# A change to a kernel

A Trainium2 kernel in Tile for eight cores. Each change is traced through the code before it is run; then its result is given, and at the end why.

## The inputs

From the reference program:

~~~python
D_MODEL = 1024
BATCH = 1
SEQ = 512
DEPTH = 1
MIX_WIDTH = D_MODEL
ATTN_WIDTH = D_MODEL // 2
HGRN_WIDTH = MIX_WIDTH - ATTN_WIDTH
DIFF_HEADS = 4
DIFF_VDIM = ATTN_WIDTH // DIFF_HEADS
DIFF_QK = DIFF_VDIM // 2
Q_BLOCK = 128
HGRN_HEADS = 4
HGRN_DIM = HGRN_WIDTH // HGRN_HEADS
HGRN_CHUNK = 64
PEER_HEADS = 8
N_KEYS = 128
N_EXPERTS = N_KEYS * N_KEYS
PEER_TOPK = 16
PEER_QDIM = 256
PEER_QHALF = PEER_QDIM // 2
PEER_TOKEN_BLOCK = 128
N_MOD = 6
EPS = 1e-6
SPLIT_SIZES = [DIFF_HEADS * 2 * DIFF_QK, DIFF_HEADS * 2 * DIFF_QK, ATTN_WIDTH,
               HGRN_WIDTH, HGRN_WIDTH, HGRN_WIDTH, HGRN_WIDTH]
IN_COLS = sum(SPLIT_SIZES)
SPLIT_POINTS = [int(v) for v in np.cumsum(SPLIT_SIZES)[:-1]]
kernel_name = "hybrid_diffattn_hgrn2_peer_block"
_drawn_inputs = setup_float32
def setup_float32(seed: int = 0) -> dict:
    key = jax.random.key(0)
    ks = jax.random.split(key, 20)
    f32 = jnp.float32
    D = D_MODEL
    nrm = lambda k, shp, s: jax.random.normal(k, shp, f32) * s
    gain = lambda k, shp: 1.0 + 0.02 * jax.random.normal(k, shp, f32)
    return {
        "x": nrm(ks[0], (BATCH, SEQ, D), 1.0),
        "c": nrm(ks[1], (BATCH, D), 1.0),
        "w_ada": nrm(ks[2], (DEPTH, D, N_MOD * D), 0.5 * D ** -0.5),
        "b_ada": nrm(ks[3], (DEPTH, N_MOD * D), 0.02),
        "g_pre_mix": gain(ks[4], (DEPTH, D)),
        "g_post_mix": gain(ks[5], (DEPTH, D)),
        "g_pre_ffn": gain(ks[6], (DEPTH, D)),
        "g_post_ffn": gain(ks[7], (DEPTH, D)),
        "w_in": nrm(ks[8], (DEPTH, D, IN_COLS), D ** -0.5),
        "lam_qk": nrm(ks[9], (DEPTH, 4, DIFF_QK), 0.1),
        "g_diff_sub": gain(ks[10], (DEPTH, DIFF_VDIM)),
        "lb_theta": nrm(ks[11], (DEPTH + 1, HGRN_WIDTH), 0.1),
        "g_hgrn_out": gain(ks[12], (DEPTH, HGRN_DIM)),
        "w_out": nrm(ks[13], (DEPTH, MIX_WIDTH, D), MIX_WIDTH ** -0.5),
        "w_pq": nrm(ks[14], (DEPTH, D, PEER_HEADS * PEER_QDIM), D ** -0.5),
        "sub_keys": nrm(ks[15], (DEPTH, PEER_HEADS, 2, N_KEYS, PEER_QHALF), PEER_QHALF ** -0.5),
        "expert_u": nrm(ks[16], (DEPTH, N_EXPERTS, D), D ** -0.5),
        "expert_v": nrm(ks[17], (DEPTH, N_EXPERTS, D), D ** -0.5),
    }
def setup_float32(seed=0):
    import zlib
    import numpy as np
    out = dict(_drawn_inputs(seed))
    spreads = {}
    factors = {'g_post_ffn': 8.0, 'lam_qk': 3.484, 'lb_theta': 4.566, 'g_hgrn_out': 3.08}
    for name, (base, spread) in spreads.items():
        noise = np.random.default_rng([zlib.crc32(name.encode()), seed]).standard_normal(out[name].shape)
        drawn = base * np.exp(spread * noise) if base else spread * noise
        out[name] = __import__('jax').numpy.asarray(drawn.astype(out[name].dtype))
    for name, factor in factors.items():
        out[name] = (out[name] * factor).astype(out[name].dtype)
    return out
def setup_inputs():
    return {k: jnp.asarray(v).astype(jnp.bfloat16) for k, v in setup_float32(0).items()}
~~~

## The kernel

This version passes the check below. Parts that the changes do not touch are left out, as marked.

~~~python
import contextlib
import ml_dtypes
import numpy as np
import concourse.bass as bass
import concourse.tile as tile
from concourse import mybir
from concourse.kernels.custom_comms.mesh import tile_mesh_einops_device
F32 = mybir.dt.float32
BF = mybir.dt.bfloat16
U32 = mybir.dt.uint32
U8 = mybir.dt.uint8
F16 = mybir.dt.float16
F32R = mybir.dt.float32r
ET = mybir.EngineType
ACTF = mybir.ActivationFunctionType
ALU = mybir.AluOpType
AX = mybir.AxisListType
GRP = [list(range(8))]
ALL = ("core_a", "core_b", "hbm")
LNEXP = "natural_log_exp_and_others"
EPS = 1e-6
def input_shard_spec():
    return {
        "c": (None, ALL),
        "w_ada": (None, ALL, None),
        "lb_theta": (None, ("core_b", "hbm")),
        "expert_u": (None, ALL, None),
        "expert_v": (None, ALL, None),
    }
def _consts():
    p = np.arange(128)
    ident = np.eye(128, dtype=np.float32)
    iota = np.broadcast_to(np.arange(128, dtype=np.float32), (128, 128))
    causal = np.where(p[None, :] > p[:, None], np.float32(-1e30), np.float32(0))
    blk = (p[:, None] // 8 == p[None, :] // 8).astype(np.float32)
    s, t = (p % 32)[:, None], np.arange(32)[None, :]
    diag = (s == t).astype(np.float32)
    masks = [((s // (2 * m) == t // (2 * m)) & ((s // m) % 2 == 0) & ((t // m) % 2 == 1)).astype(np.float32) for m in (1, 2, 4, 8, 16)]
    return np.concatenate([ident, iota, causal, blk, diag] + masks, axis=1).astype(ml_dtypes.bfloat16)
def kernel(tc, ins, outs):
    nc = tc.nc
    V, S, G, T = nc.vector, nc.scalar, nc.gpsimd, nc.tensor
    PS = bass.MemoryType.PSUM
    out = outs[0]
    def mm(o, l, r, start, stop, **kw):
        T.matmul(o, lhsT=l, rhs=r, start=start, stop=stop, **kw)
    def tt(eng, o, a, b, op):
        eng.tensor_tensor(out=o, in0=a, in1=b, op=op)
    def ts(eng, o, i, s1, op0, s2=None, op1=None):
        kw = {} if op1 is None else {"op1": op1}
        eng.tensor_scalar(out=o, in0=i, scalar1=s1, scalar2=s2, op0=op0, **kw)
    def act(o, i, f, **kw):
        S.activation(out=o, in_=i, func=f, **kw)
    def cp(eng, o, i):
        if eng is S:
            S.activation(out=o, in_=i, func=ACTF.Copy)
        else:
            eng.tensor_copy(out=o, in_=i)
    MUL, ADD, SUB = ALU.mult, ALU.add, ALU.subtract
    pid_sp = nc.sync.partition_id()
    pid = nc.partition_id()
    pid4 = pid // 4
    with contextlib.ExitStack() as es:
        cst = es.enter_context(tc.tile_pool(name="cst", bufs=1))
        psp = es.enter_context(tc.tile_pool(name="psp", bufs=1, space=PS))
        banks = [psp.tile([128, 512], F32, name=f"bk{i}") for i in range(8)]
        def bk(i):
            return banks[i][:]
        def bkb(i):
            return banks[i][:].bitcast(BF)
        es.enter_context(tc.manual_schedule(engines={ET.PE, ET.Activation, ET.DVE, ET.SP}))
        ctab = nc.inline_tensor(_consts(), name="ctab")
        cbf = cst.tile([128, 704], BF, name="cbf")
        identb = cbf[:, 0:128]
        iotab = cbf[:, 128:256]
        causb = cbf[:, 256:384]
        identf = cst.tile([128, 128], F32, name="identf")
        blkones = cst.tile([128, 128], F32, name="blkones")
        lmask = cst.tile([128, 5, 32], U8, name="lmask")
        onesr = cst.tile([128, 128], F32R, name="onesr")
        onesf = cst.tile([128, 128], F32, name="onesf")
        epsb = cst.tile([128, 1], F32, name="epsb")
        mhalf = cst.tile([128, 4], F32, name="mhalf")
        vecs = cst.tile([128, 84], F32, name="vecs")
        mod = cst.tile([128, 48], F32, name="mod")
        A1 = cst.tile([128, 8], F32, name="A1")
        G1 = cst.tile([128, 8], F32, name="G1")
        A2 = cst.tile([128, 8], F32, name="A2")
        G2 = cst.tile([128, 8], F32, name="G2")
        lam = cst.tile([128, 1], F32, name="lam")
        lbc = cst.tile([128, 5], F32, name="lbc")
        UT = cst.tile([128, 8, 2048], BF, name="UT")
        keyT = cst.tile([128, 16, 128], BF, name="keyT")
        xoT = cst.tile([128, 8, 64], F32, name="xoT")
        x1T = cst.tile([128, 8, 64], F32, name="x1T")
        qhl = cst.tile([128, 16, 2, 64], BF, name="qhl")
        h2hl = cst.tile([128, 2, 8, 64], BF, name="h2hl")
        h2all = cst.tile([128, 8, 8, 64], BF, name="h2all")
        x1t = cst.tile([128, 4, 128], F32, name="x1t")
        G2t = cst.tile([128, 128], F32, name="G2t")
        wout = cst.tile([128, 8, 1024], BF, name="wout")
        wpq = cst.tile([128, 8, 2048], BF, name="wpq")
        tm = cst.tile([128, 5, 128], F32, name="tm")
# ... lines 104 to 106 left out
        V.tensor_copy(out=onesr[:], in_=onesf[:])
        with contextlib.ExitStack() as ea:
            pa = ea.enter_context(tc.tile_pool(name="pa", bufs=1))
            wz = pa.tile([128, 128], BF, name="wz")
            G.memset(wz[:], 0.0)
            cc = pa.tile([128, 1], BF, name="cc")
            wada = pa.tile([128, 6144], BF, name="wada")
            xt = pa.tile([128, 4, 1024], BF, name="xt")
            rows = pa.tile([84, 128], BF, name="rows")
            lqb = pa.tile([128, 4, 64], BF, name="lqb")
            win = pa.tile([128, 8, 4, 128], BF, name="win")
            xo = pa.tile([64, 1024], BF, name="xo")
            keys = pa.tile([128, 16, 128], BF, name="keys")
            mp_a = pa.tile([128, 16], F32, name="mp_a")
            mp_b = pa.tile([128, 32], F32, name="mp_b")
            cs = pa.tile([128, 8, 64], F16, name="cs")
            cr = pa.tile([128, 8, 64], F16, name="cr")
# ... lines 124 to 127 left out
            for i in range(2):
                dma(out=wada[:, 1024 * i:1024 * i + 1024], in_=ins["w_ada"][0, :, 1024 * i:1024 * i + 1024])
            for i in range(4):
                (dma2 if i % 2 else dma)(out=xt[:, i, :], in_=ins["x"][0, i * 128:(i + 1) * 128, :])
            col0 = (pid_sp % 4) * 128 + (pid_sp // 4) * 1536
            def load_win(j):
                dma(out=win[:, :, j, :], in_=ins["w_in"][0, :, bass.ds(col0 + j * 512, 128)].rearrange("(k p) c -> p k c", p=128))
# ... lines 135 to 142 left out
            cf = pa.tile([128, 4], F32, name="cf")
            chl = pa.tile([128, 2], BF, name="chl")
# ... lines 145 to 151 left out
            def modcols(ps, lo, js):
                for j in js:
                    mm(ps[:, j, :], wada[:, (lo + j) * 128:(lo + j + 1) * 128], chl[:], True, True)
            def modsum(mr, lo, n):
                V.tensor_reduce(out=mod[:, lo:lo + n], in_=mr[:].rearrange("p r f -> p f r"), axis=AX.X, op=ADD)
                tt(V, mod[:, lo:lo + n], mod[:, lo:lo + n], vecs[:, lo:lo + n], ADD)
            def warm(n):
                for _ in range(n):
                    mm(bk(7)[:, 384:512], wz[:], wz[:], True, True)
# ... lines 161 to 165 left out
            mr_a = pa.tile([128, 8, 16], F32, name="mr_a")
            tile_mesh_einops_device(tc, mr_a[:], mp_a[:], repeat="R P F -> S P R F", replica_groups=GRP)
            uq = [pa.tile([128, 2, 1024], BF, name="uq", bufs=4) for _ in range(8)]
            def load_u(i):
                dma(out=uq[i][:], in_=ins["expert_u"][0, 256 * i:256 * i + 256, :].rearrange("(b p) d -> p b d", p=128))
# ... lines 171 to 177 left out
            for i in range(2):
                dma(out=wout[:, 4 * i:4 * i + 4, :], in_=ins["w_out"][0, 512 * i:512 * i + 512, :].rearrange("(k p) d -> p k d", p=128))
            def load_pq(i):
                dma(out=wpq[:, :, 512 * i:512 * i + 512], in_=ins["w_pq"][0, :, 512 * i:512 * i + 512].rearrange("(k p) d -> p k d", p=128))
            dma(out=keys[:], in_=ins["sub_keys"][0, :, :, :, :].rearrange("h j n d -> n (h j) d"))
            dma(out=xo[:], in_=ins["x"][0, bass.ds(pid_sp * 64, 64), :])
            load_pq(0)
            ssq = pa.tile([128, 4], F32, name="ssq")
            rst = pa.tile([128, 4], F32, name="rst")
            sqj = pa.tile([128, 1024], BF, name="sqj")
            dgh = pa.tile([128, 4, 128], BF, name="dgh")
            dgl = pa.tile([128, 4, 128], BF, name="dgl")
            sqv = pa.tile([128, 1024], BF, name="sqv")
# ... lines 191 to 197 left out
            for i in range(4):
                ts(V, dgh[:, i, :], identf[:], rst[:, i:i + 1], MUL)
            for i in range(4):
                V.scalar_tensor_tensor(out=dgl[:, i, :], in0=identf[:], scalar=rst[:, i:i + 1], in1=dgh[:, i, :], op0=MUL, op1=SUB)
# ... lines 202 to 204 left out
            XB = (0, 1, 2, 3, 6, 7, 0, 1)
            def xtr(k, i):
                o = bk(XB[k])[:, i * 128:(i + 1) * 128]
                mm(o, xt[:, i, k * 128:(k + 1) * 128], dgh[:, i, :], True, False)
                mm(o, xt[:, i, k * 128:(k + 1) * 128], dgl[:, i, :], False, True)
# ... lines 210 to 214 left out
            hh = pa.tile([128, 8, 512], F16, name="hh")
# ... lines 216 to 225 left out
            for k in range(8):
                mm(bk(7), win[:, k, 3, :], hh[:, k, :], k == 0, k == 7)
            for i in range(4):
                for k in range(8):
                    mm(bk(6)[:, i * 128:(i + 1) * 128], hh[:, k, i * 128:(i + 1) * 128], win[:, k, 2, :], k == 0, k == 7)
            lqp = pa.tile([128, 2, 64], F32, name="lqp")
            lqs = pa.tile([128, 2], F32, name="lqs")
# ... lines 233 to 250 left out
            gate = pa.tile([128, 512], F32, name="gate")
            vv = pa.tile([128, 4, 128], F32, name="vv")
            def utr(e, bank, eng):
                up = bkb(bank).rearrange("p (a b) -> p a b", b=128)
                for k in range(8):
                    T.transpose(up[:, k, :], uq[e // 2][:, e % 2, k * 128:(k + 1) * 128], identb)
                cp(eng, UT[:, :, e * 128:(e + 1) * 128], up)
            xf32 = xt[:].rearrange("p a b -> p (a b)").bitcast(F32)
            hf32 = hh[:].rearrange("p a b -> p (a b)").bitcast(F32)
            with tc.If(pid4 < 1) as cmp:
                with contextlib.ExitStack() as e3:
                    sa = e3.enter_context(tc.tile_pool(name="sa", bufs=2))
                    sb1 = e3.enter_context(tc.tile_pool(name="sb1", bufs=1))
                    kT = sb1.tile([128, 512], F32, name="kT")
                    qT = sb1.tile([128, 512], F32, name="qT")
                    V.tensor_copy(out=kT[:], in_=bk(5))
                    cp(S, qT[:], bk(4))
                    aT = sb1.tile([128, 4, 512], F32, name="aT")
                    eo = sb1.tile([128, 1024], F32, name="eo")
                    def scores(q):
                        nk = (q + 1) * 128
                        for j in range(2):
                            s = bk(2 * (q % 2) + j)
                            l = qT[64 * j:64 * j + 64, q * 128:nk]
                            if q:
                                mm(s[:, :nk - 128], l, kT[64 * j:64 * j + 64, :nk - 128], True, True)
                            mm(s[:, nk - 128:nk], l, kT[64 * j:64 * j + 64, nk - 128:nk], True, False)
                            mm(s[:, nk - 128:nk], identb, causb, False, True)
                    def soft_a(q):
                        nk = (q + 1) * 128
                        st = sa.tile([128, 8], F32, name="st")
                        e = (eo[:] if q % 2 else xf32[:, 0:1024]).rearrange("p (a b) -> p a b", a=2)
                        for j in range(2):
                            s = bk(2 * (q % 2) + j)
                            V.tensor_reduce(out=st[:, j:j + 1], in_=s[:, :nk], axis=AX.X, op=ALU.max)
                            ts(V, st[:, 2 + j:3 + j], st[:, j:j + 1], -0.125, MUL)
                            act(e[:, j, :nk], s[:, :nk], ACTF.Exp, scale=0.125, bias=st[:, 2 + j:3 + j], accum_out=st[:, 4 + j:5 + j])
                        return st, e
                    def soft_b(q, st, e):
                        nk = (q + 1) * 128
                        V.reciprocal(out=st[:, 6:8], in_=st[:, 4:6])
                        tt(V, st[:, 7:8], st[:, 7:8], lam[:], MUL)
                        ts(V, e[:, 0, :nk], e[:, 0, :nk], st[:, 6:7], MUL)
                        V.scalar_tensor_tensor(out=e[:, 1, :nk], in0=e[:, 1, :nk], scalar=st[:, 7:8], in1=e[:, 0, :nk], op0=MUL, op1=ADD)
                    def atrans(q, e):
                        tp = bk(4 + q % 2).rearrange("p (a b) -> p a b", b=128)
                        for k in range(q + 1):
                            T.transpose(tp[:, k, :], e[:, 1, k * 128:(k + 1) * 128], identf[:])
                        cp(S, aT[:, 0:q + 1, q * 128:(q + 1) * 128], tp[:, 0:q + 1, :])
                    scores(0)
                    scores(1)
                    cp(S, vv[:].rearrange("p a b -> p (a b)"), bk(6))
                    V.tensor_copy(out=gate[:], in_=onesf[:, 0:1].to_broadcast([128, 512]))
                    ts(V, gate[:], gate[:], vecs[:, 82:83], MUL, 0.8, MUL)
                    psB = bk(7)[:, 0:64].rearrange("p (a b) -> p a b", b=2)
                    modcols(psB, 16, range(0, 32))
                    se = [soft_a(0)]
                    V.tensor_reduce(out=mp_b[:], in_=psB, axis=AX.X, op=ADD)
                    for q in range(4):
                        if q < 3:
                            se.append(soft_a(q + 1))
                        soft_b(q, *se[q])
                        utr(2 * q, 6, V)
                        utr(2 * q + 1, 7, S)
                        atrans(q, se[q][1])
                        if q + 2 < 4:
                            scores(q + 2)
                    for i in range(4):
                        for k in range(i + 1):
                            mm(bk(0)[:, i * 128:(i + 1) * 128], vv[:, k, :], aT[:, k, i * 128:(i + 1) * 128], k == 0, k == i)
            with cmp.Else():
                with contextlib.ExitStack() as e3:
                    sb1 = e3.enter_context(tc.tile_pool(name="sh", bufs=1))
                    def ht(nm, n=512):
                        return sb1.tile([128, n], F32, name=nm)
                    th, fT, tq, tg, gg = (ht(n) for n in ("th", "fT", "tq", "tg", "gg"))
                    QA = [ht(f"QA{h}", 256) for h in range(2)]
                    KB = [ht(f"KB{h}", 256) for h in range(2)]
# ... lines 329 to 332 left out
                    H = [slice(0, 256), slice(256, 512)]
                    act(th[:], bk(5), ACTF.Tanh, scale=0.5)
# ... lines 335 to 352 left out
                    def upd(m, hf, last=False):
                        nb = 128 // m
                        qv = QA[hf][:].rearrange("p (n two m) -> p n two m", two=2, m=m)
                        kv = KB[hf][:].rearrange("p (n two m) -> p n two m", two=2, m=m)
                        tv = Ts[m][:].rearrange("p (h n two) -> p h n two", h=2, two=2)[:, hf]
                        tt(V, qv[:, :, 1, :], qv[:, :, 1, :], tv[:, :, 0:1].to_broadcast([128, nb, m]), MUL)
                        tt(V, kv[:, :, 0, :], kv[:, :, 0, :], tv[:, :, 1:2].to_broadcast([128, nb, m]), MUL)
                    def diagmm(bank, hf, rhs):
                        o = bk(bank)[:, 0:64].rearrange("p (i t) -> p i t", t=32)
                        for i in range(2):
                            for j in range(4):
                                sl = slice(i * 128 + 32 * j, i * 128 + 32 * j + 32)
                                mm(o[32 * j:32 * j + 32, i, :], KB[hf][:, sl], rhs[:, sl], True, True, tile_position=(0, 32 * j))
                        return o
                    psB = bk(5)[:, 64:128].rearrange("p (a b) -> p a b", b=2)
                    filler = [lambda e=e: utr(e, 6 + e % 2, S) for e in range(8)]
                    def fill(n=1):
                        for _ in range(n):
                            if filler:
                                filler.pop(0)()
                    def sdv(hf):
                        return Sd[hf][:].rearrange("p (a b) -> p a b", a=2)
# ... lines 375 to 377 left out
                    for lev in range(5):
# ... lines 379 to 387 left out
                        fill()
# ... lines 389 to 422 left out
                    fill(20)
                    for i in range(4):
                        for k in range(i + 1):
                            mm(bk(0)[:, i * 128:(i + 1) * 128], vv[:, k, :], So[:, k, i * 128:(i + 1) * 128], k == 0, k == i)
            S.preload_act_table_set(LNEXP)
            sq = pa.tile([128, 512], F32R, name="sq")
            rs = hf32[:, 0:512]
            go = hf32[:, 512:1024]
            for h in range(2):
                sl = slice(256 * h, 256 * h + 256)
                act(sq[:, sl], bk(0)[:, sl], ACTF.Square)
                tt(V, go[:, sl], gate[:, sl], bk(0)[:, sl], MUL)
                mm(bk(1 + h)[:, 0:256], onesr[:], sq[:, sl], True, True)
            for h in range(2):
                sl = slice(256 * h, 256 * h + 256)
                act(rs[:, sl], bk(1 + h)[:, 0:256], ACTF.Ln, scale=1.0 / 128, bias=epsb[:])
# ... lines 439 to 441 left out
            mr_b = pa.tile([128, 8, 32], F32, name="mr_b")
            tile_mesh_einops_device(tc, mr_b[:], mp_b[:], repeat="R P F -> S P R F", replica_groups=GRP, stream="b")
            V.tensor_copy(out=wpq[0:1, 0, 512:513], in_=cs[0:1, 0, 0:1])
            for i in range(4, 8):
                load_u(i)
            for i in range(1, 4):
                load_pq(i)
# ... lines 449 to 457 left out
            modsum(mr_b, 16, 32)
# ... lines 459 to 465 left out
            sq2 = pa.tile([128, 8, 64], F32R, name="sq2")
            r2 = pa.tile([128, 64], F32, name="r2")
            r3 = pa.tile([128, 64], F32, name="r3")
            t1 = hf32[:, 1024:1536].rearrange("p (a b) -> p a b", b=64)
            def bc8(a):
                return a.unsqueeze(2).to_broadcast([128, 8, 64])
            def colnorm(src, bank, r):
                mm(bk(bank), onesr[:], sq2[:].rearrange("p a b -> p (a b)"), True, True)
                V.tensor_reduce(out=r[:], in_=bk(bank).rearrange("p (a b) -> p b a", b=64), axis=AX.X, op=ADD)
                act(r[:], r[:], ACTF.Ln, scale=1.0 / 1024, bias=epsb[:])
                act(r[:], r[:], ACTF.Exp, scale=-0.5)
            act(sq2[:], yp, ACTF.Square)
            tt(V, t1, yp, bc8(G1[:]), MUL)
            colnorm(None, 1, r2)
            utr(8, 6, S)
            utr(9, 7, S)
            tt(V, t1, t1, r2[:].unsqueeze(1).to_broadcast([128, 8, 64]), MUL)
            tt(V, x1T[:], t1, xoT[:], ADD)
            act(sq2[:], x1T[:], ACTF.Square)
            tt(V, t1, x1T[:], bc8(A2[:]), MUL)
            colnorm(None, 2, r3)
            utr(10, 6, S)
            utr(11, 7, S)
            tt(V, t1, t1, r3[:].unsqueeze(1).to_broadcast([128, 8, 64]), MUL)
            sh2 = bc8(mod[:, 24:32])
            tt(V, h2hl[:, 0, :, :], t1, sh2, ADD)
            tile_mesh_einops_device(tc, h2all[:].rearrange("p r k t -> p r (k t)"), h2hl[:, 0, :, :].rearrange("p k t -> p (k t)"), repeat="R P F -> S P R F", replica_groups=GRP)
            tt(V, t1, t1, h2hl[:, 0, :, :], SUB)
            tt(V, h2hl[:, 1, :, :], t1, sh2, ADD)
# ... lines 495 to 505 left out
            for i in range(4):
                cp(S, tm[:, i, :].rearrange("p (t k) -> p t k", k=8), x1T[:, :, i * 16:(i + 1) * 16].rearrange("p k t -> p t k"))
            cp(S, tm[:, 4, :].rearrange("p (t k) -> p t k", k=8), G2[:].unsqueeze(1).to_broadcast([128, 16, 8]))
        with contextlib.ExitStack() as ep:
            pb = ep.enter_context(tc.tile_pool(name="pb", bufs=1))
            pw = ep.enter_context(tc.tile_pool(name="pw", bufs=2))
            VV = pb.tile([128, 16, 1024], BF, name="VV")
# ... lines 513 to 519 left out
            for c in range(2):
# ... lines 521 to 528 left out
                ss = pw.tile([128, 2, 2, 128], F32, name="ss")
                cp(S, ss[:], sp)
                Ss.append(ss)
            def dense_a(b):
                ap_ = bk((0, 1, 4)[b % 3])
                for k in range(8):
                    mm(ap_, UT[:, k, b * 128:(b + 1) * 128], h2all[:, :, k, :], k == 0, k == 7)
                act(Ag[:, b, :, :], ap_.rearrange("p (r t) -> p r t", t=64), ACTF.Gelu)
            def select_a(c):
                ss = Ss[c]
                v16 = pw.tile([128, 2, 2, 16], F32, name="v16")
                i16 = pw.tile([128, 2, 2, 16], U32, name="i16")
                s2 = pw.tile([128, 2, 2, 128], F32, name="s2", bufs=1)
# ... lines 542 to 550 left out
                cand = pw.tile([128, 2, 256], F32, name="cand", bufs=1)
                cand2 = pw.tile([128, 2, 256], F32, name="cand2", bufs=1)
                ts_ = pw.tile([128, 2, 16], F32, name="ts_")
                pos = pw.tile([128, 2, 16], U32, name="pos")
# ... lines 555 to 562 left out
                gt = pw.tile([128, 2, 16], F32, name="gt", bufs=1)
# ... lines 564 to 570 left out
                ib = pw.tile([128, 2, 2, 16], BF, name="ib")
                V.tensor_copy(out=ib[:], in_=i16[:])
                return gt, pos, ib
            def select_b(st):
                gt, pos, ib = st
                act(gt[:], gt[:], ACTF.Tanh, scale=0.5)
                qn = pw.tile([128, 3, 32], F32, name="qn")
                ab = pw.tile([128, 2, 32], U32, name="ab")
                abf = pw.tile([128, 2, 32], BF, name="abf")
# ... lines 580 to 583 left out
                eq = pw.tile([128, 2, 32, 16], BF, name="eq", bufs=1)
# ... lines 585 to 590 left out
                gu = pw.tile([128, 2, 16], F32, name="gu", bufs=1)
                gz = pw.tile([128, 2], F32, name="gz")
# ... lines 593 to 598 left out
                qt = pw.tile([128, 3, 32], F32, name="qt")
                V.transpose(out=qt[:].rearrange("p a b -> p (a b)"), in_=qn[:].rearrange("p a b -> p (a b)"))
                qp2 = pw.tile([128, 2, 32, 2], BF, name="qp2")
                V.tensor_copy(out=qp2[:], in_=qt[:, 0:2, :].unsqueeze(3).to_broadcast([128, 2, 32, 2]))
                gp2 = pw.tile([128, 32, 2], BF, name="gp2")
# ... lines 604 to 606 left out
            def onehots(qg, h):
                qp2, gp2 = qg
                oh = []
                for x in range(2):
                    o = pw.tile([128, 16, 128], BF, name=f"oh{x}")
                    ov = o[:].rearrange("p t (a b) -> p t a b", b=2)
                    tt(V, ov, iob, qp2[:, x, 16 * h:16 * h + 16, :].unsqueeze(2).to_broadcast([128, 16, 64, 2]), ALU.is_equal)
                    if x == 0:
                        tt(V, ov, ov, gp2[:, 16 * h:16 * h + 16, :].unsqueeze(2).to_broadcast([128, 16, 64, 2]), MUL)
                    oh.append(o)
                return oh
            def gates(oh, tix):
                Gs = wof[:, 2048 * (tix % 2):2048 * (tix % 2) + 2048].rearrange("p (i t) -> p i t", t=16)
                for t4 in range(4):
                    gp = bk(2 + t4 % 2).rearrange("p (t i) -> p t i", i=128)
                    for t in range(4):
                        mm(gp[:, t, :], oh[1][:, t4 * 4 + t, :], oh[0][:, t4 * 4 + t, :], True, True)
                    cp(S, Gs[:, :, t4 * 4:t4 * 4 + 4].rearrange("p i t -> p t i"), gp)
                Gr = wof[:, 4096 + 2048 * (tix % 2):4096 + 2048 * (tix % 2) + 2048].rearrange("p (r i t) -> p r i t", i=16, t=16)
                tile_mesh_einops_device(tc, Gr.rearrange("p r i t -> p r (i t)"), Gs.rearrange("p (s i) t -> p s (i t)", s=8), rearrange="R P S F -> S P R F", replica_groups=GRP, stream="g")
                return Gr
            def weights(Gr, tix, eng):
                Wc = wpf[:, 8192 + 2048 * tix:8192 + 2048 * tix + 2048].rearrange("p (b r t) -> p b r t", r=8, t=16)
                for q in range(4):
                    sl = slice(4 * q, 4 * q + 4)
                    tt(eng, Wc[:, sl, :, :], Gr[:, :, sl, :].rearrange("p r b t -> p b r t"), Ag[:, sl, :, 16 * tix:16 * tix + 16], MUL)
                return Wc
            def outmm(Wc, pr, d):
                for b in range(16):
                    mm(bk(2 * pr + d), Wc[:, b, :, :], VV[:, b, 512 * d:512 * d + 512], b == 0, b == 15)
            def outsend(pr):
                ys = pw.tile([128, 8, 128], BF, name="ys")
                cp(S, ys[:, 0:4, :].rearrange("p a b -> p (a b)"), bk(2 * pr))
                V.tensor_copy(out=ys[:, 4:8, :].rearrange("p a b -> p (a b)"), in_=bk(2 * pr + 1))
                yr = pw.tile([128, 8, 128], BF, name="yr")
                tile_mesh_einops_device(tc, yr[:], ys[:], rearrange="R (S a) b c -> S (a b) R c", replica_groups=GRP)
                return yr
            def final(yr, tix):
# ... lines 645 to 647 left out
                st2 = pw.tile([128, 2], F32, name="st2")
                jk = pw.tile([128, 128], F32, name="jk")
# ... lines 650 to 654 left out
                fo = pw.tile([128, 128], F32, name="fo")
                V.scalar_tensor_tensor(out=fo[:], in0=yp2, scalar=st2[:, 1:2], in1=G2t[:], op0=MUL, op1=MUL)
                fb = pw.tile([128, 128], BF, name="fb")
                tt(V, fb[:], fo[:], x1t[:, tix, :], ADD)
                fr = pw.tile([128, 8, 128], BF, name="fr")
# ... lines 660 to 708 left out
~~~

## The check

Each version is built for the chip and then run in the instruction-level simulator with its race detector on. The run must end, and the outputs must be finite and agree with the reference within bounds. A version can fail by a data race, a semaphore race, a deadlock, NaN or inf, wrong values, a read of memory that it has not written, or a refusal by the build. The simulator fills memory that was never written with NaN and refuses most reads of bytes that still belong to an earlier tile. Tile gives a tile its slot at its first write; tiles of one tag take their slots in the order in which the code first writes them, while other ready work may be reordered; a deadlock over slots is found when the kernel is built.

## Change 1, to the kernel above

~~~diff
--- before.py
+++ after.py
@@ -92,7 +92,7 @@
         UT = cst.tile([128, 8, 2048], BF, name="UT")
         keyT = cst.tile([128, 16, 128], BF, name="keyT")
         xoT = cst.tile([128, 8, 64], F32, name="xoT")
-        x1T = cst.tile([128, 8, 64], F32, name="x1T")
+        x1T = [cst.tile([128, 8, 32], F32, name=f"x1T{h}") for h in range(2)]
         qhl = cst.tile([128, 16, 2, 64], BF, name="qhl")
         h2hl = cst.tile([128, 2, 8, 64], BF, name="h2hl")
         h2all = cst.tile([128, 8, 8, 64], BF, name="h2all")
@@ -125,10 +125,10 @@
             dma(out=cc[:], in_=ins["c"][:, :].rearrange("o p -> p o"))
             dma2(out=cbf[:, 0:256], in_=ctab[:, 0:256])
             S.preload_act_table_set("exp_and_others")
+            for i in range(4):
+                (dma2 if i % 2 else dma)(out=xt[:, i, :], in_=ins["x"][0, i * 128:(i + 1) * 128, :])
             for i in range(2):
                 dma(out=wada[:, 1024 * i:1024 * i + 1024], in_=ins["w_ada"][0, :, 1024 * i:1024 * i + 1024])
-            for i in range(4):
-                (dma2 if i % 2 else dma)(out=xt[:, i, :], in_=ins["x"][0, i * 128:(i + 1) * 128, :])
             col0 = (pid_sp % 4) * 128 + (pid_sp // 4) * 1536
             def load_win(j):
                 dma(out=win[:, :, j, :], in_=ins["w_in"][0, :, bass.ds(col0 + j * 512, 128)].rearrange("(k p) c -> p k c", p=128))
@@ -195,10 +195,11 @@
                     act(sqj[:], xt[:, i, :], ACTF.Square, accum_out=ssq[:, i:i + 1])
             act(rst[:], ssq[:], ACTF.Ln, scale=1.0 / 1024, bias=epsb[:])
             act(rst[:], rst[:], ACTF.Exp, scale=-0.5)
-            for i in range(4):
-                ts(V, dgh[:, i, :], identf[:], rst[:, i:i + 1], MUL)
-            for i in range(4):
-                V.scalar_tensor_tensor(out=dgl[:, i, :], in0=identf[:], scalar=rst[:, i:i + 1], in1=dgh[:, i, :], op0=MUL, op1=SUB)
+            for i0 in (0, 2):
+                for i in (i0, i0 + 1):
+                    ts(V, dgh[:, i, :], identf[:], rst[:, i:i + 1], MUL)
+                for i in (i0, i0 + 1):
+                    V.scalar_tensor_tensor(out=dgl[:, i, :], in0=identf[:], scalar=rst[:, i:i + 1], in1=dgh[:, i, :], op0=MUL, op1=SUB)
             vps = bkb(5)[:, 0:84]
             T.transpose(vps, rows[:], identb[:84, :84])
             V.tensor_copy(out=vecs[:], in_=vps)
@@ -223,11 +224,13 @@
                 if k < 2:
                     for i in range(4):
                         xtr(k + 6, i)
-            for k in range(8):
-                mm(bk(7), win[:, k, 3, :], hh[:, k, :], k == 0, k == 7)
-            for i in range(4):
+            def proj_g():
                 for k in range(8):
-                    mm(bk(6)[:, i * 128:(i + 1) * 128], hh[:, k, i * 128:(i + 1) * 128], win[:, k, 2, :], k == 0, k == 7)
+                    mm(bk(7), win[:, k, 3, :], hh[:, k, :], k == 0, k == 7)
+            def proj_v():
+                for i in range(4):
+                    for k in range(8):
+                        mm(bk(6)[:, i * 128:(i + 1) * 128], hh[:, k, i * 128:(i + 1) * 128], win[:, k, 2, :], k == 0, k == 7)
             lqp = pa.tile([128, 2, 64], F32, name="lqp")
             lqs = pa.tile([128, 2], F32, name="lqs")
             tt(V, lbc[:, 0:1], vecs[:, 80:81], vecs[:, 81:82], SUB)
@@ -257,68 +260,7 @@
                 cp(eng, UT[:, :, e * 128:(e + 1) * 128], up)
             xf32 = xt[:].rearrange("p a b -> p (a b)").bitcast(F32)
             hf32 = hh[:].rearrange("p a b -> p (a b)").bitcast(F32)
-            with tc.If(pid4 < 1) as cmp:
-                with contextlib.ExitStack() as e3:
-                    sa = e3.enter_context(tc.tile_pool(name="sa", bufs=2))
-                    sb1 = e3.enter_context(tc.tile_pool(name="sb1", bufs=1))
-                    kT = sb1.tile([128, 512], F32, name="kT")
-                    qT = sb1.tile([128, 512], F32, name="qT")
-                    V.tensor_copy(out=kT[:], in_=bk(5))
-                    cp(S, qT[:], bk(4))
-                    aT = sb1.tile([128, 4, 512], F32, name="aT")
-                    eo = sb1.tile([128, 1024], F32, name="eo")
-                    def scores(q):
-                        nk = (q + 1) * 128
-                        for j in range(2):
-                            s = bk(2 * (q % 2) + j)
-                            l = qT[64 * j:64 * j + 64, q * 128:nk]
-                            if q:
-                                mm(s[:, :nk - 128], l, kT[64 * j:64 * j + 64, :nk - 128], True, True)
-                            mm(s[:, nk - 128:nk], l, kT[64 * j:64 * j + 64, nk - 128:nk], True, False)
-                            mm(s[:, nk - 128:nk], identb, causb, False, True)
-                    def soft_a(q):
-                        nk = (q + 1) * 128
-                        st = sa.tile([128, 8], F32, name="st")
-                        e = (eo[:] if q % 2 else xf32[:, 0:1024]).rearrange("p (a b) -> p a b", a=2)
-                        for j in range(2):
-                            s = bk(2 * (q % 2) + j)
-                            V.tensor_reduce(out=st[:, j:j + 1], in_=s[:, :nk], axis=AX.X, op=ALU.max)
-                            ts(V, st[:, 2 + j:3 + j], st[:, j:j + 1], -0.125, MUL)
-                            act(e[:, j, :nk], s[:, :nk], ACTF.Exp, scale=0.125, bias=st[:, 2 + j:3 + j], accum_out=st[:, 4 + j:5 + j])
-                        return st, e
-                    def soft_b(q, st, e):
-                        nk = (q + 1) * 128
-                        V.reciprocal(out=st[:, 6:8], in_=st[:, 4:6])
-                        tt(V, st[:, 7:8], st[:, 7:8], lam[:], MUL)
-                        ts(V, e[:, 0, :nk], e[:, 0, :nk], st[:, 6:7], MUL)
-                        V.scalar_tensor_tensor(out=e[:, 1, :nk], in0=e[:, 1, :nk], scalar=st[:, 7:8], in1=e[:, 0, :nk], op0=MUL, op1=ADD)
-                    def atrans(q, e):
-                        tp = bk(4 + q % 2).rearrange("p (a b) -> p a b", b=128)
-                        for k in range(q + 1):
-                            T.transpose(tp[:, k, :], e[:, 1, k * 128:(k + 1) * 128], identf[:])
-                        cp(S, aT[:, 0:q + 1, q * 128:(q + 1) * 128], tp[:, 0:q + 1, :])
-                    scores(0)
-                    scores(1)
-                    cp(S, vv[:].rearrange("p a b -> p (a b)"), bk(6))
-                    V.tensor_copy(out=gate[:], in_=onesf[:, 0:1].to_broadcast([128, 512]))
-                    ts(V, gate[:], gate[:], vecs[:, 82:83], MUL, 0.8, MUL)
-                    psB = bk(7)[:, 0:64].rearrange("p (a b) -> p a b", b=2)
-                    modcols(psB, 16, range(0, 32))
-                    se = [soft_a(0)]
-                    V.tensor_reduce(out=mp_b[:], in_=psB, axis=AX.X, op=ADD)
-                    for q in range(4):
-                        if q < 3:
-                            se.append(soft_a(q + 1))
-                        soft_b(q, *se[q])
-                        utr(2 * q, 6, V)
-                        utr(2 * q + 1, 7, S)
-                        atrans(q, se[q][1])
-                        if q + 2 < 4:
-                            scores(q + 2)
-                    for i in range(4):
-                        for k in range(i + 1):
-                            mm(bk(0)[:, i * 128:(i + 1) * 128], vv[:, k, :], aT[:, k, i * 128:(i + 1) * 128], k == 0, k == i)
-            with cmp.Else():
+            with tc.If(pid4 > 0) as cmp:
                 with contextlib.ExitStack() as e3:
                     sb1 = e3.enter_context(tc.tile_pool(name="sh", bufs=1))
                     def ht(nm, n=512):
@@ -331,6 +273,8 @@
                     So = xf32.rearrange("p (a b) -> p a b", a=4)
                     G.memset(So, 0.0)
                     H = [slice(0, 256), slice(256, 512)]
+                    proj_g()
+                    proj_v()
                     act(th[:], bk(5), ACTF.Tanh, scale=0.5)
                     act(tq[:], bk(4), ACTF.Tanh, scale=0.5)
                     ts(V, fT[:], th[:], lbc[:, 1:2], MUL, lbc[:, 2:3], ADD)
@@ -365,7 +309,7 @@
                                 mm(o[32 * j:32 * j + 32, i, :], KB[hf][:, sl], rhs[:, sl], True, True, tile_position=(0, 32 * j))
                         return o
                     psB = bk(5)[:, 64:128].rearrange("p (a b) -> p a b", b=2)
-                    filler = [lambda e=e: utr(e, 6 + e % 2, S) for e in range(8)]
+                    filler = [lambda e=e: utr(e, 6 + e % 2, S) for e in range(4)]
                     def fill(n=1):
                         for _ in range(n):
                             if filler:
@@ -385,7 +329,8 @@
                             modcols(psB, 16, range(16 * lev - 16, 16 * lev))
                         if lev == 3:
                             V.tensor_reduce(out=mp_b[:], in_=psB, axis=AX.X, op=ADD)
-                        fill()
+                        if lev != 1:
+                            fill()
                     for hf in range(2):
                         o4 = bk(2 * hf).rearrange("p (i t) -> p i t", t=128)
                         for i in range(2):
@@ -420,32 +365,109 @@
                         cp(S if i else V, So[:, i, 256:512], bk(4 + i)[:, 128:384])
                     V.scalar_tensor_tensor(out=gate[:], in0=tg[:], scalar=1.0, in1=gg[:], op0=ADD, op1=MUL)
                     ts(V, gate[:], gate[:], vecs[:, 83:84], MUL, 0.5, MUL)
-                    fill(20)
                     for i in range(4):
                         for k in range(i + 1):
-                            mm(bk(0)[:, i * 128:(i + 1) * 128], vv[:, k, :], So[:, k, i * 128:(i + 1) * 128], k == 0, k == i)
+                            mm(bk(1 + i // 2)[:, (i % 2) * 128:(i % 2) * 128 + 128], vv[:, k, :], So[:, k, i * 128:(i + 1) * 128], k == 0, k == i)
+            with cmp.Else():
+                with contextlib.ExitStack() as e3:
+                    sa = e3.enter_context(tc.tile_pool(name="sa", bufs=2))
+                    sb1 = e3.enter_context(tc.tile_pool(name="sb1", bufs=1))
+                    kT = sb1.tile([128, 512], F32, name="kT")
+                    qT = sb1.tile([128, 512], F32, name="qT")
+                    V.tensor_copy(out=kT[:], in_=bk(5))
+                    cp(S, qT[:], bk(4))
+                    aT = sb1.tile([128, 4, 512], F32, name="aT")
+                    eo = sb1.tile([128, 1024], F32, name="eo")
+                    def scores(q):
+                        nk = (q + 1) * 128
+                        for j in range(2):
+                            s = bk(2 * (q % 3) + j)
+                            l = qT[64 * j:64 * j + 64, q * 128:nk]
+                            if q:
+                                mm(s[:, :nk - 128], l, kT[64 * j:64 * j + 64, :nk - 128], True, True)
+                            mm(s[:, nk - 128:nk], l, kT[64 * j:64 * j + 64, nk - 128:nk], True, False)
+                            mm(s[:, nk - 128:nk], identb, causb, False, True)
+                    def soft_a(q):
+                        nk = (q + 1) * 128
+                        st = sa.tile([128, 8], F32, name="st")
+                        e = (eo[:] if q % 2 else xf32[:, 0:1024]).rearrange("p (a b) -> p a b", a=2)
+                        for j in range(2):
+                            s = bk(2 * (q % 3) + j)
+                            V.tensor_reduce(out=st[:, j:j + 1], in_=s[:, :nk], axis=AX.X, op=ALU.max)
+                            ts(V, st[:, 2 + j:3 + j], st[:, j:j + 1], -0.125, MUL)
+                            act(e[:, j, :nk], s[:, :nk], ACTF.Exp, scale=0.125, bias=st[:, 2 + j:3 + j], accum_out=st[:, 4 + j:5 + j])
+                        return st, e
+                    def soft_b(q, st, e):
+                        nk = (q + 1) * 128
+                        V.reciprocal(out=st[:, 6:8], in_=st[:, 4:6])
+                        tt(V, st[:, 7:8], st[:, 7:8], lam[:], MUL)
+                        ts(V, e[:, 0, :nk], e[:, 0, :nk], st[:, 6:7], MUL)
+                        V.scalar_tensor_tensor(out=e[:, 1, :nk], in0=e[:, 1, :nk], scalar=st[:, 7:8], in1=e[:, 0, :nk], op0=MUL, op1=ADD)
+                    def atrans(q, e):
+                        tp = bk(6).rearrange("p (a b) -> p a b", b=128)
+                        for k in range(q + 1):
+                            T.transpose(tp[:, k, :], e[:, 1, k * 128:(k + 1) * 128], identf[:])
+                        cp(S, aT[:, 0:q + 1, q * 128:(q + 1) * 128], tp[:, 0:q + 1, :])
+                    def ut(e, eng):
+                        utr(e, 7, eng)
+                    scores(0)
+                    scores(1)
+                    proj_v()
+                    scores(2)
+                    se = [soft_a(0)]
+                    cp(S, vv[:].rearrange("p a b -> p (a b)"), bk(6))
+                    se.append(soft_a(1))
+                    soft_b(0, *se[0])
+                    psB = bk(7)[:, 0:64].rearrange("p (a b) -> p a b", b=2)
+                    modcols(psB, 16, range(0, 16))
+                    atrans(0, se[0][1])
+                    scores(3)
+                    se.append(soft_a(2))
+                    soft_b(1, *se[1])
+                    modcols(psB, 16, range(16, 32))
+                    atrans(1, se[1][1])
+                    V.tensor_reduce(out=mp_b[:], in_=psB, axis=AX.X, op=ADD)
+                    se.append(soft_a(3))
+                    soft_b(2, *se[2])
+                    ut(0, S)
+                    atrans(2, se[2][1])
+                    ut(1, V)
+                    soft_b(3, *se[3])
+                    ut(2, S)
+                    V.tensor_copy(out=gate[:], in_=onesf[:, 0:1].to_broadcast([128, 512]))
+                    ts(V, gate[:], gate[:], vecs[:, 82:83], MUL, 0.8, MUL)
+                    atrans(3, se[3][1])
+                    ut(3, V)
+                    po = (bk(1), bk(2))
+                    for i in range(4):
+                        for k in range(i + 1):
+                            mm(po[i // 2][:, (i % 2) * 128:(i % 2) * 128 + 128], vv[:, k, :], aT[:, k, i * 128:(i + 1) * 128], k == 0, k == i)
+            load_u(4)
+            load_u(5)
+            pn = ea.enter_context(tc.tile_pool(name="pn", bufs=1))
             S.preload_act_table_set(LNEXP)
-            sq = pa.tile([128, 512], F32R, name="sq")
+            sq = pn.tile([128, 512], F32R, name="sq")
             rs = hf32[:, 0:512]
             go = hf32[:, 512:1024]
             for h in range(2):
                 sl = slice(256 * h, 256 * h + 256)
-                act(sq[:, sl], bk(0)[:, sl], ACTF.Square)
-                tt(V, go[:, sl], gate[:, sl], bk(0)[:, sl], MUL)
-                mm(bk(1 + h)[:, 0:256], onesr[:], sq[:, sl], True, True)
+                act(sq[:, sl], bk(1 + h)[:, 0:256], ACTF.Square)
+                tt(V, go[:, sl], gate[:, sl], bk(1 + h)[:, 0:256], MUL)
+                mm(bk(3 + h)[:, 0:256], onesr[:], sq[:, sl], True, True)
             for h in range(2):
                 sl = slice(256 * h, 256 * h + 256)
-                act(rs[:, sl], bk(1 + h)[:, 0:256], ACTF.Ln, scale=1.0 / 128, bias=epsb[:])
+                act(rs[:, sl], bk(3 + h)[:, 0:256], ACTF.Ln, scale=1.0 / 128, bias=epsb[:])
                 act(rs[:, sl], rs[:, sl], ACTF.Exp, scale=-0.5)
                 tt(V, cs[:].rearrange("p r t -> p (r t)")[:, sl], go[:, sl], rs[:, sl], MUL)
             tile_mesh_einops_device(tc, cr[:], cs[:], rearrange="R P S F -> S P R F", replica_groups=GRP)
-            mr_b = pa.tile([128, 8, 32], F32, name="mr_b")
+            mr_b = pn.tile([128, 8, 32], F32, name="mr_b")
             tile_mesh_einops_device(tc, mr_b[:], mp_b[:], repeat="R P F -> S P R F", replica_groups=GRP, stream="b")
             V.tensor_copy(out=wpq[0:1, 0, 512:513], in_=cs[0:1, 0, 0:1])
-            for i in range(4, 8):
-                load_u(i)
-            for i in range(1, 4):
-                load_pq(i)
+            load_pq(1)
+            load_u(6)
+            load_u(7)
+            load_pq(2)
+            load_pq(3)
             xop = bkb(7)[:, 0:512].rearrange("p (a b) -> p a b", b=64)
             for k in range(8):
                 T.transpose(xop[:, k, :], xo[:, k * 128:(k + 1) * 128], identb[:64, :64])
@@ -455,6 +477,8 @@
                 for j in range(8):
                     T.transpose(kp[:, j, :], keys[:, 8 * i + j, :], identb)
                 cp(S if i else V, keyT[:, 8 * i:8 * i + 8, :], kp)
+            for e in range(4, 8):
+                utr(e, (5, 6)[e % 2], S if e % 2 else V)
             modsum(mr_b, 16, 32)
             tt(V, G1[:], mod[:, 16:24], vecs[:, 56:64], MUL)
             V.scalar_tensor_tensor(out=A2[:], in0=mod[:, 32:40], scalar=1.0, in1=vecs[:, 64:72], op0=ADD, op1=MUL)
@@ -463,35 +487,45 @@
             for d in range(8):
                 for k in range(8):
                     mm(yp[:, d, :], wout[:, k, d * 128:(d + 1) * 128], cr[:, k, :], k == 0, k == 7)
-            sq2 = pa.tile([128, 8, 64], F32R, name="sq2")
-            r2 = pa.tile([128, 64], F32, name="r2")
-            r3 = pa.tile([128, 64], F32, name="r3")
-            t1 = hf32[:, 1024:1536].rearrange("p (a b) -> p a b", b=64)
-            def bc8(a):
-                return a.unsqueeze(2).to_broadcast([128, 8, 64])
-            def colnorm(src, bank, r):
-                mm(bk(bank), onesr[:], sq2[:].rearrange("p a b -> p (a b)"), True, True)
-                V.tensor_reduce(out=r[:], in_=bk(bank).rearrange("p (a b) -> p b a", b=64), axis=AX.X, op=ADD)
-                act(r[:], r[:], ACTF.Ln, scale=1.0 / 1024, bias=epsb[:])
-                act(r[:], r[:], ACTF.Exp, scale=-0.5)
-            act(sq2[:], yp, ACTF.Square)
-            tt(V, t1, yp, bc8(G1[:]), MUL)
-            colnorm(None, 1, r2)
+            sh2 = mod[:, 24:32]
+            def bch(a):
+                return a.unsqueeze(2).to_broadcast([128, 8, 32])
+            def bcr(a):
+                return a[:].unsqueeze(1).to_broadcast([128, 8, 32])
+            sqh = [pn.tile([128, 8, 32], F32R, name=f"sqh{h}") for h in range(2)]
+            rh = [pn.tile([128, 32], F32, name=f"rh{h}") for h in range(2)]
+            th_ = [pn.tile([128, 8, 32], F32, name=f"th{h}") for h in range(2)]
+            t2h = [pn.tile([128, 8, 32], F32, name=f"t2h{h}") for h in range(2)]
+            T32 = [slice(0, 32), slice(32, 64)]
+            def rsum(bank0):
+                for h in range(2):
+                    mm(bk(bank0 + h)[:, 0:256], onesr[:], sqh[h][:].rearrange("p a b -> p (a b)"), True, True)
+                for h in range(2):
+                    V.tensor_reduce(out=rh[h][:], in_=bk(bank0 + h)[:, 0:256].rearrange("p (a b) -> p b a", b=32), axis=AX.X, op=ADD)
+                    act(rh[h][:], rh[h][:], ACTF.Ln, scale=1.0 / 1024, bias=epsb[:])
+                    act(rh[h][:], rh[h][:], ACTF.Exp, scale=-0.5)
+            for h in range(2):
+                act(sqh[h][:], yp[:, :, T32[h]], ACTF.Square)
+            for h in range(2):
+                tt(V, th_[h][:], yp[:, :, T32[h]], bch(G1[:]), MUL)
+            rsum(1)
             utr(8, 6, S)
+            for h in range(2):
+                tt(V, th_[h][:], th_[h][:], bcr(rh[h]), MUL)
+                tt(V, x1T[h][:], th_[h][:], xoT[:, :, T32[h]], ADD)
+                act(sqh[h][:], x1T[h][:], ACTF.Square)
+                tt(G, t2h[h][:], x1T[h][:], bch(A2[:]), MUL)
             utr(9, 7, S)
-            tt(V, t1, t1, r2[:].unsqueeze(1).to_broadcast([128, 8, 64]), MUL)
-            tt(V, x1T[:], t1, xoT[:], ADD)
-            act(sq2[:], x1T[:], ACTF.Square)
-            tt(V, t1, x1T[:], bc8(A2[:]), MUL)
-            colnorm(None, 2, r3)
-            utr(10, 6, S)
-            utr(11, 7, S)
-            tt(V, t1, t1, r3[:].unsqueeze(1).to_broadcast([128, 8, 64]), MUL)
-            sh2 = bc8(mod[:, 24:32])
-            tt(V, h2hl[:, 0, :, :], t1, sh2, ADD)
+            rsum(3)
+            utr(10, 5, S)
+            for h in range(2):
+                tt(V, t2h[h][:], t2h[h][:], bcr(rh[h]), MUL)
+                tt(V, h2hl[:, 0, :, T32[h]], t2h[h][:], bch(sh2), ADD)
             tile_mesh_einops_device(tc, h2all[:].rearrange("p r k t -> p r (k t)"), h2hl[:, 0, :, :].rearrange("p k t -> p (k t)"), repeat="R P F -> S P R F", replica_groups=GRP)
-            tt(V, t1, t1, h2hl[:, 0, :, :], SUB)
-            tt(V, h2hl[:, 1, :, :], t1, sh2, ADD)
+            utr(11, 6, S)
+            for h in range(2):
+                tt(V, t2h[h][:], t2h[h][:], h2hl[:, 0, :, T32[h]], SUB)
+                tt(V, h2hl[:, 1, :, T32[h]], t2h[h][:], bch(sh2), ADD)
             for c4 in range(4):
                 qp = bk(c4 % 2)[:, 0:256].rearrange("p (a b) -> p a b", b=64)
                 for j in range(4):
@@ -504,7 +538,7 @@
                 tt(V, qhl[:, c4 * 4:c4 * 4 + 4, 1, :], qp, qhl[:, c4 * 4:c4 * 4 + 4, 0, :], SUB)
                 utr(12 + c4, 6 + c4 % 2, S if c4 % 2 else V)
             for i in range(4):
-                cp(S, tm[:, i, :].rearrange("p (t k) -> p t k", k=8), x1T[:, :, i * 16:(i + 1) * 16].rearrange("p k t -> p t k"))
+                cp(S, tm[:, i, :].rearrange("p (t k) -> p t k", k=8), x1T[i // 2][:, :, (i % 2) * 16:(i % 2) * 16 + 16].rearrange("p k t -> p t k"))
             cp(S, tm[:, 4, :].rearrange("p (t k) -> p t k", k=8), G2[:].unsqueeze(1).to_broadcast([128, 16, 8]))
         with contextlib.ExitStack() as ep:
             pb = ep.enter_context(tc.tile_pool(name="pb", bufs=1))
~~~

### Trace

**Step 1. Hunks.**
(a) `x1T` becomes two [128,8,32] F32 tiles.
(b) The `xt` loads are issued before the first two `wada` loads.
(c) `dgh`/`dgl` are written in pairs.
(d) The projections into banks 7 and 6 become `proj_g` and `proj_v`.
(e) The branches swap under `tc.If(pid4 > 0)`. HGRN calls both projections, fills only `utr` 0 to 3, and writes its result to banks 1 and 2.
(f) Attention rotates scores over banks 0 to 5, uses bank 6 for `proj_v` and `atrans`, bank 7 for `psB` and `ut`, and ends in banks 1 and 2.
(g) `load_u(4)` and `load_u(5)` follow the If, and pool `pn` opens. The norm reads banks 1 and 2 and writes 3 and 4.
(h) `load_u(6)` and `load_u(7)` are written between `load_pq` calls, ahead of a new `utr(4..7)` loop.
(i) The residual and ffn norm are split into token halves, with one multiply on G.
(j) `tm` reads `x1T[i // 2]`.

**Step 2. Loads and diagonals.** The loads in (b) fill the same bytes from the same sources, and each consumer depends on the tile. In (c), `dgl[:, i]` reads `dgh[:, i]`, which the first inner loop of the same pair wrote. Closed.

**Step 3. Branch sense and projections.** `pid4 = pid // 4` is 0 for cores 0 to 3 and 1 for cores 4 to 7. `pid4 > 0` sends cores 4 to 7 to HGRN, as the old Else did. Does attention miss `proj_g`? Its gate is `onesf` times `vecs`, and its bank 7 is first written by `modcols`, so no reader of that projection exists there. HGRN calls both before `act(th[:], bk(5), ...)`. `hh` is overwritten through `hf32` only after the If in the printed lines, so the moved reads precede that. Some HGRN lines are left out.

**Step 4. HGRN fillers.** The list holds e = 0..3. `fill()` runs at lev 0, 2, 3, 4, which pops `utr(0)` to `utr(3)`; none is left when `fill(20)` disappears. `modcols` runs at lev 1 and 2 and the reduce at lev 3, unchanged. Final matmuls: i=0 and 1 go to bank 1 columns 0 and 128, i=2 and 3 to bank 2. Each group ends before the next starts in that bank, so a start that clears the bank's written-bits (as the Trainium skill's PSUM page states) only exposes finished sums, whose data stay.

**Step 5. Attention banks.** q=0 uses banks 0,1; q=1 uses 2,3; q=2 uses 4,5; q=3 uses 0,1 again. Does `scores(2)` destroy the projections in banks 4 and 5? `V.tensor_copy(out=kT[:], in_=bk(5))` and `cp(S, qT[:], bk(4))` come first, and the matmuls read those copies. `scores(3)` comes after `soft_a(0)`, the last reader of banks 0 and 1. Bank 6: `proj_v`, then the `vv` copy, then `atrans(0)`; each later `atrans` follows the previous `cp` to `aT`. Bank 7: `psB` takes columns 0 to 31 of 64, then 32 to 63; nothing else writes it before `V.tensor_reduce(out=mp_b[:], in_=psB, ...)`, which stands before `ut(0, S)`. The final banks 1 and 2 were last read by `soft_a(3)` (bank 1) and `soft_a(1)` (bank 2). No bank is lost.

**Step 6. Attention buffers.** `st` has two slots: `st` of q=2 is first written after `soft_b(0)`, and `st` of q=3 after `soft_b(1)`. `xf32` is rewritten by `soft_a(2)` after `atrans(0)`; `eo` by `soft_a(3)` after `atrans(1)`. The sums read `aT[:, k, i*128...]` with k ≤ i, exactly what `atrans(i)` writes. Can queues cross? PE runs scores 0, 1, `proj_v`, scores 2, modcols, `atrans(0)`, scores 3. V reaches `soft_b(0)` having needed only scores 0 and 1 and their exps; S needs `proj_v` for `vv`, which PE issues before waiting on `soft_b(0)`. No cycle.

**Step 7. Slots of `uq`.** Four slots, eight tiles. `uq[4]` and `uq[5]` need `uq[0]` and `uq[1]` released; their readers, `utr(0..3)`, are all in the branches before. `load_u(6)` is written before `utr(4)` and `utr(5)`, the readers of `uq[2]`. Does this close a cycle? If the queue is SP, it stops at `load_u(6)`, with `load_u(7)`, `load_pq(2)` and `load_pq(3)` behind it. PE must reach `utr(4)`: before it come the norm matmuls, the `xo` transposes and the `keys` transposes, whose loads were issued long before. Bank 5 and 6 evacuations are on V and S; ahead of them stand the `wpq` marker copy, which needs `cs`, and the xo/key copies, partly left out. The `cr` and `mr_b` exchanges are written before `load_u(6)`; their first printed consumers, `modsum(mr_b, ...)` and the `yp` matmuls, come after `utr(7)`. Nothing printed that `utr(4..7)` needs lies behind the blocked load. First writes of the tag remain in order 4, 5, 6, 7, and on engines that `tc.manual_schedule` does not list other ready work may move past. The wait opens.

**Step 8. Pool `pn`.** Size per partition: `sq` 2048, `mr_b` 1024, `sqh` 2048, `rh` 256, `th_` 2048, `t2h` 2048, total 9472 bytes. It opens after the branch pools close (attention alone held kT, qT, aT, eo: 16 KiB), while `pa` loses 5632 bytes. It fits. `mr_b` may lie over branch tiles and is written by other cores: can a fast peer write while this core is still in its branch? A collective has ready signals that peers wait for, and the destination is a tile whose write Tile orders behind earlier holders of its bytes. The helper's code is not printed; the handshake closes this as far as the lines go.

**Step 9. Norm after the branches.** h=0 reads `bk(1)[:, 0:256]`, tokens of i=0,1, matching gate columns 0:256. S and V both read the bank; Tile serialises two engines on one bank. Sums go to banks 3 and 4, and Ln reads the same.

**Step 10. Token halves.** `sqh[h]` is [128,8,32], moving 256 columns; the rearranged reduction gives [128,32], the shape of `rh[h]`. `rsum(3)` overwrites `rh` after the `th_` multiplies read it. `yp` has all its reads before `rsum(1)` writes banks 1 and 2, so its hidden bank does not matter. `tt(G, t2h...)` has only SBUF F32 operands, legal on GpSimd; `A2` was written by V earlier, `x1T[h]` just before. The low part stays t2h − hi + shift, and `sh2` is now the raw slice passed through `bch`. `utr(8..11)` use banks 6, 7, 5, 6, each after an earlier copy.

**Step 11. `tm`.** i=2 reads `x1T[1]` tokens 0:16, old 32:48; i=3 reads 16:32, old 48:64. Right. Other uses of the old name, if any, would sit in left-out lines; none is printed.

**Step 12. Weighing.** No fault follows from the printed lines. The riskiest access is `load_u(6)` ahead of the readers of `uq[2]`; it is closed by `for e in range(4, 8): utr(...)`, whose inputs do not queue behind that load. Second is `mr_b` in recycled space. The forecast is a pass.

Verdict before the run: it passes the check (chance of passing: 80 in 100).

### Result

The version passed the check.

## Why change 1 passed

A near version deadlocked:

~~~text
concourse.bass_interp.DeadlockException: Deadlock detected!
Tile uq_266 (needed by I-285, InstDMACopy from kernel.py::170) is waiting for a slot of tag 'uq' (without tag= or offset=, a tile's tag is its name) of pool 'pa' (bufs=4); all of that tag's slots are held by uq_262, uq_263, uq_264, uq_265.
If the tiles on a line above must be live at the same time, raise bufs= for their tag or give some of them another tag.
Core 0, ins I-286, InstDMACopy from kernel.py::170 deadlocked waiting for instruction I-285, InstDMACopy from kernel.py::170 to start in instruction I-286
[cut]
~~~

From that version to this one:

~~~diff
--- before.py
+++ after.py
@@ -183,6 +183,4 @@
             dma(out=xo[:], in_=ins["x"][0, bass.ds(pid_sp * 64, 64), :])
             load_pq(0)
-            load_u(4)
-            load_u(5)
             ssq = pa.tile([128, 4], F32, name="ssq")
             rst = pa.tile([128, 4], F32, name="rst")
@@ -445,4 +443,6 @@
                         for k in range(i + 1):
                             mm(po[i // 2][:, (i % 2) * 128:(i % 2) * 128 + 128], vv[:, k, :], aT[:, k, i * 128:(i + 1) * 128], k == 0, k == i)
+            load_u(4)
+            load_u(5)
             pn = ea.enter_context(tc.tile_pool(name="pn", bufs=1))
             S.preload_act_table_set(LNEXP)
~~~

The weak spot is the `uq` tag: `bufs=4` for eight tiles. `load_u(4)` and `load_u(5)` are the first writes of the fifth and sixth tiles, so each waits for a slot. `utr(e, ...)` reads `uq[e // 2]`; `uq[0]` and `uq[1]` are free only after `utr(0)` to `utr(3)`, which stand inside both arms of `tc.If(pid4 > 0)`.

In the near version both loads stood after `load_pq(0)`, before the If. The message states the rest: `uq_266` waits for a slot while `uq_262` to `uq_265` hold all four, and I-286, from the same source line, waits for I-285 to start. Likely these are `load_u(5)` behind `load_u(4)` on one queue. The language's rules decide it: inside the `tc.manual_schedule` region, which lists SP, a load on that queue and the If keep their written order, and an If is scheduled as one unit that is not interleaved with the instructions outside it, so while a load ordered before it is held, the readers in its arms are not scheduled and cannot free the slot.

Here the loads follow the join, after those readers. The original kernel was protected likewise: `for i in range(4, 8): load_u(i)` stood after the If. `load_u(6)` and `load_u(7)` also precede their releasing readers `utr(4)` to `utr(7)`, but no If is printed between, and no printed input of those readers queues behind the loads.

The near version's deadlock is found in the build, so it yields no program for a chip.

The trace in hindsight. Step 7 decided it: it counted four slots for eight tiles and placed `utr(0..3)` "in the branches before" the two loads. It did not say that the If boundary, with the order that `tc.manual_schedule` fixes, makes that placement necessary; step 12 ranked `load_u(6)` first, whereas the near run broke at a load before the If. The result settles, for this check, the doubts about `load_u(6)` and `mr_b` in recycled space. Guesses or left-out lines: the queue of `dma` and "other ready work may move past" in step 7, the `modcols` condition in step 4, the exchange helper in step 8, and HGRN's hidden uses of banks 1 and 2.

To carry over. When a load of a tag with fewer slots than tiles is moved across an If, check where the readers that free its slot stand: inside a `tc.manual_schedule` region that lists the load's engine, a load held before the If cannot be released by readers inside its arms.
